# A change to a kernel

A Trainium2 kernel in raw Bass. Each change is traced through the code before it is run; then its result is given, and at the end why.

## The inputs

From the reference program:

~~~python
D_MODEL = 1024
BATCH = 1
SEQ = 512
DEPTH = 1
DEC_BATCH = 1
DEC_SEQ = 1024
PAST_LEN = 128
N_MEM = 256
GRID_W = 64
HEAD_DIM = 64
D_MIX = D_MODEL
D_SGU = D_MIX // 2
SGU_HEADS = D_SGU // HEAD_DIM
D_NA = D_MIX - D_SGU
NA_HEADS = D_NA // HEAD_DIM
D_IN = 2 * D_SGU + 3 * D_NA
CHUNK = 128
NA_KH_MAX = 8
NA_KW = 16
NA_QCOLS = 16
NA_KCOLS = 2 * NA_KW
N_COL_BLOCKS = GRID_W // NA_QCOLS
XA_HEADS = 4
XA_HEAD_DIM = 128
D_XA = XA_HEADS * XA_HEAD_DIM
N_GROUPS = 4
EXPERTS_PER_GROUP = 8
N_EXPERTS = N_GROUPS * EXPERTS_PER_GROUP
TOP_K_IN_GROUP = 2
D_EXPERT = 128
EPS = 1e-6
kernel_name = 'hymba_gmlp_natten_hmoe_encoder'
_drawn_inputs = setup_inputs
def setup_inputs(seed: int = 0) -> dict:
    key = jax.random.key(seed)
    ks = jax.random.split(key, 32)
    nrm = lambda k, shape, s: jax.random.normal(k, shape, jnp.float32) * s
    gain = lambda k, shape: 1.0 + 0.02 * jax.random.normal(k, shape, jnp.float32)
    L = DEPTH
    return {
        'x_prompt': nrm(ks[0], (BATCH, SEQ, D_MODEL), 1.0),
        'x_sample': nrm(ks[1], (DEC_BATCH, DEC_SEQ, D_MODEL), 1.0),
        'mem_prompt': nrm(ks[2], (BATCH, N_MEM, D_MODEL), 1.0),
        'mem_sample': nrm(ks[3], (DEC_BATCH, N_MEM, D_MODEL), 1.0),
        'g_mix': gain(ks[4], (L, D_MODEL)),
        'w_in': nrm(ks[5], (L, D_MODEL, D_IN), D_MODEL ** -0.5),
        'g_sgu_v': gain(ks[6], (L, D_SGU)),
        'sgu_w': nrm(ks[7], (L, SGU_HEADS, CHUNK, CHUNK), CHUNK ** -0.5),
        'sgu_b': 1.0 + nrm(ks[8], (L, SGU_HEADS, CHUNK), 0.02),
        'na_rpb': nrm(ks[9], (L, NA_HEADS, 2 * NA_KH_MAX - 1, 2 * NA_KW - 1), 0.1),
        'g_out_a': gain(ks[10], (L, D_SGU)),
        'g_out_b': gain(ks[11], (L, D_NA)),
        'w_out': nrm(ks[12], (L, D_MIX, D_MODEL), D_MIX ** -0.5),
        'g_xattn': gain(ks[13], (L, D_MODEL)),
        'g_mem': gain(ks[14], (L, D_MODEL)),
        'w_xq': nrm(ks[15], (L, D_MODEL, D_XA), D_MODEL ** -0.5),
        'w_xkv': nrm(ks[16], (L, D_MODEL, 2 * D_XA), D_MODEL ** -0.5),
        'w_xo': nrm(ks[17], (L, D_XA, D_MODEL), D_XA ** -0.5),
        'g_moe': gain(ks[18], (L, D_MODEL)),
        'w_router_group': nrm(ks[19], (L, D_MODEL, N_GROUPS), D_MODEL ** -0.5),
        'w_router_expert': nrm(ks[20], (L, D_MODEL, N_EXPERTS), D_MODEL ** -0.5),
        'w_exp_gate': nrm(ks[21], (L, N_EXPERTS, D_MODEL, D_EXPERT), D_MODEL ** -0.5),
        'w_exp_up': nrm(ks[22], (L, N_EXPERTS, D_MODEL, D_EXPERT), D_MODEL ** -0.5),
        'w_exp_down': nrm(ks[23], (L, N_EXPERTS, D_EXPERT, D_MODEL), D_EXPERT ** -0.5),
        'g_final': gain(ks[24], (D_MODEL,)),
    }
def setup_inputs(seed=0):
    import zlib
    import numpy as np
    out = dict(_drawn_inputs(seed))
    spreads = {}
    factors = {'g_sgu_v': 3.302,
     'sgu_b': 3.382,
     'g_out_a': 2.897,
     'g_out_b': 2.825,
     'g_xattn': 8.0,
     'g_mem': 5.429,
     'g_final': 8.114,
     'g_moe': 8.0}
    for name, (base, spread) in spreads.items():
        noise = np.random.default_rng([zlib.crc32(name.encode()), seed]).standard_normal(out[name].shape)
        drawn = base * np.exp(spread * noise) if base else spread * noise
        out[name] = __import__('jax').numpy.asarray(drawn.astype(out[name].dtype))
    for name, factor in factors.items():
        out[name] = (out[name] * factor).astype(out[name].dtype)
    return out
~~~

## The kernel

This version passes the check below. Parts that the changes do not touch are left out, as marked.

~~~python
import concourse.bass as bass
from concourse import mybir
from contextlib import ExitStack
F32 = mybir.dt.float32
F32R = mybir.dt.float32r
I32 = mybir.dt.int32
ALU = mybir.AluOpType
ACT = mybir.ActivationFunctionType
AX = mybir.AxisListType.X
P = 128
D = 1024
KT = D // P
SEQ_P, SEQ_S = 512, 1024
T = SEQ_P + SEQ_S
NT = T // P
CH = 512
NCH = T // CH
N_MEM = 256
HALF = 512
NH = 8
HD = 64
NPAIR = NH // 2
GW = 64
KC = 32
# ... lines 25 to 28 left out
KREL = 12
XH = 4
# ... lines 31 to 34 left out
MASKED = -1.0e30
NA_SCALE = HD ** -0.5
XA_SCALE = P ** -0.5
NA_GROUPS = [((0, 1), 4, False), ((0, 1), 0, False),
# ... lines 39 to 44 left out
def hymba_encoder(nc, a, y_prompt, y_sample):
    ctx = ExitStack()
    with ctx:
        def sem(name):
            return ctx.enter_context(nc.semaphore(name))
        def pair(name):
            return [sem(f"{name}_{j}") for j in range(2)]
        used = [0]
        def at(kb, *shape, dt=F32):
            used[0] += 1
            base = nc.sbuf_base + (-nc.sbuf_base) % 32
            return nc.alloc_sbuf_tensor_at(f"at_{kb}_{used[0]}".replace(".", "_"), [P, *shape], dt, offset=base + int(kb * 1024))[:]
        bank = [ctx.enter_context(nc.psum_tensor(f"bank{i}", [P, 512], F32)) for i in range(8)]
        def dram(name, shape, dt=F32):
            return nc.dram_tensor(name, shape, dt, kind="Internal").ap()
        y_mix = dram("y_mix", [T, 2 * HALF])
        v_att = dram("v_att", [T, HALF])
        rpb_pad = dram("rpb_pad", [NH * 15, 96])
        xn_moe = dram("xn_moe", [T, D])
        slot_tok = dram("slot_tok", [NBLK * P, 1], I32)
        y_exp = dram("y_exp", [NBLK * P, D])
        ident = at(192, P)
# ... lines 67 to 71 left out
        ms = small[:, 64:96]
        ms_eps = small[:, 96:128]
        rs = small[:, 128:160]
        na_st = small[:, 160:192]
        xa_st = small[:, 192:224]
# ... lines 77 to 88 stand in the diff
        na_bias = at(96, NPAIR, 3, KREL, KC)
        na_bias_row = at(114, NPAIR, 3, KREL, KC)
        w_qk = [at(132 + 4 * j, KT, P) for j in range(2)]
        w_qk_hi = [at(kb, KT, P, dt=F32R) for kb in (140, 194)]
        w_qk_lo = [at(132 + 4 * j, KT, P, dt=F32R) for j in range(2)]
        xT_hi = at(0, KT, T, dt=F32R)
        xT_lo = at(48, KT, T, dt=F32R)
        bias_src = at(200, 3, 15, KC)
        pad_t = at(206, 96)
        qk = at(144, NH, T)
        vals = at(0, NKG * 4, HALF)
# ... lines 100 to 103 left out
        H = at(0, NT, D)
        w_out = [at(48 + 16 * n, KT, HALF) for n in range(2)]
        w_out_hi = [at(kb, KT, HALF, dt=F32R) for kb in (80, 128)]
        w_out_lo = [at(48 + 16 * n, KT, HALF, dt=F32R) for n in range(2)]
        y_cat = [at(96 + 4 * j, D) for j in range(2)]
        x_res = [at(104 + 4 * j, D) for j in range(2)]
        y_T = [at(112 + 4 * j, KT, P) for j in range(2)]
        y_hi = [at(176 + 4 * j, KT, P, dt=F32R) for j in range(2)]
        y_lo = [at(112 + 4 * j, KT, P, dt=F32R) for j in range(2)]
        yb_junk = at(198, HALF)
        mem_in = [at(120 + 4 * j, D) for j in range(2)]
        w_xkv = at(144, KT, D)
        mem_T = at(176, KT, 4 * P)
        k_mem = at(128, XH, 4 * P)
        v_mem = at(136, 4, HALF)
        hs = [at(194 + 4 * j, D) for j in range(2)]
        w_xq = at(80, KT, HALF)
        w_xo = at(144, XH, D)
        h_T = at(176, KT, CH)
# ... lines 123 to 126 left out
        r_T = [at(168 + 4 * j, KT, P) for j in range(2)]
        w_rt = at(202, KT, NG + NE)
# ... lines 129 to 148 left out
        before = at(182.5, P)
# ... lines 150 to 155 left out
        w_gu = [at(kb, 2, KT, FE) for kb in slots_kb]
        w_dn = [at(kb + 8, D) for kb in slots_kb]
        x_g = [at(144 + 4 * j, D) for j in range(2)]
        x_gT = [at(152 + 4 * j, KT, P) for j in range(2)]
# ... lines 160 to 162 left out
        y_st = [at(164 + 4 * j, D) for j in range(2)]
        y_g = [[at(144 + 8 * j + 4 * n, D) for n in range(2)] for j in range(2)]
        out_st = [at(160 + 4 * j, D) for j in range(2)]
        gf_row = at(172, D)
        blk = ctx.enter_context(nc.Block())
        w_in_here = [sem(f"w_in_here_{n}") for n in range(3)]
        consts_here = sem("consts_here")
        sgu_w_here = sem("sgu_w_here")
        x_here = pair("x_here")
        w_qk_here = pair("w_qk_here")
        pad_here, bias_here = sem("pad_here"), sem("bias_here")
        vals_here = [sem(f"vals_here_{n}") for n in range(NKG // 2)]
        v_stored, ya_stored = pair("v_stored"), pair("ya_stored")
        na_stored = pair("na_stored")
# ... lines 177 to 183 stand in the diff
                             "mix_bias", "ya_mul", "ya_sq", "ya_eps", "ya_rs", "yan_ready"))
        att_done, att_copied = sem("att_done"), sem("att_copied")
        qk_done, qk_evac_v, qk_evac_s = pair("qk_done"), pair("qk_evac_v"), pair("qk_evac_s")
        hi_made, lo_made = sem("hi_made"), sem("lo_made")
# ... lines 188 to 192 left out
        y_here, xr_here = pair("y_here"), pair("xr_here")
        yb_ready, yt_done = pair("yb_ready"), pair("yt_done")
        yT_evac, wo_done, h_added = sem("yT_evac"), sem("wo_done"), pair("h_added")
        mem_here = pair("mem_here")
        n_sq, n_eps, n_rs, n_ready, nt_done, nt_evac = (sem(n) for n in ("n_sq", "n_eps", "n_rs", "n_ready", "nt_done", "nt_evac"))
        xn_stored = pair("xn_stored")
# ... lines 199 to 206 left out
        xg_here = pair("xg_here")
        xgt_done, xgt_evac, gu_done, e_silu, e_act, et_done, et_evac, y_done, y_evac_s, y_evac_v = (
            sem(n) for n in ("xgt_done", "xgt_evac", "gu_done", "e_silu", "e_act", "et_done", "et_evac", "y_done", "y_evac_s", "y_evac_v"))
        y_sent, all_sent, unused_filled = pair("y_sent"), sem("all_sent"), sem("unused_filled")
        f_add, f_out = sem("f_add"), sem("f_out")
        yg_here, out_sent = pair("yg_here"), pair("out_sent")
# ... lines 213 to 223 left out
        for c in range(NCH):
            nxt = []
            if c + 1 < NCH:
                stages += [("T", norms.index(("h", TPC * (c + 1) + n))) for n in range(TPC)]
                nxt = [("q", c + 1, h) for h in range(XH)]
            stages += [("S", 8 * c + s) for s in range(4)]
            for s in range(8):
                if s < len(nxt):
                    stages.append(("mm", len(groups)))
                    groups.append(nxt[s])
# ... lines 234 to 272 left out
        def expert_blocks(eng, body):
            rounds = NE // RING
            for n in range(RING):
                body(n, n // 2, n, 0, False)
            with eng.Fori(1, rounds - 1) as r:
                for n in range(RING):
                    body(RING * r + n, RING // 2 * r + n // 2, n, r, False)
            for n in range(RING):
                r = rounds - 1
                body(RING * r + n, RING // 2 * r + n // 2, n, r, n == RING - 1)
        def overflow_blocks(eng, body):
            used = eng.value_load(over_n[0:1, 0:1], min_val=0, max_val=NOVER)
            with eng.Fori(0, NOVER // 4) as i:
                for n in range(4):
                    with eng.If(used > 4 * i + n):
                        body(NE + 4 * i + n, NE // 2 + 2 * i + n // 2, n, NE // RING + i)
# ... lines 289 to 302 stand in the diff
            dve.wait_ge(hi_made, place + 1)
            nc.vector.tensor_tensor(lo, x, hi.bitcast(F32), ALU.subtract).then_inc(lo_made, 1)
        def split_products(out, terms):
            for k, (w_hi, w_lo, x_hi, x_lo) in enumerate(terms):
                nc.tensor.matmul(out, w_hi, x_hi, start=(k == 0), stop=False)
                nc.tensor.matmul(out, w_lo, x_hi, start=False, stop=False)
                last = nc.tensor.matmul(out, w_hi, x_lo, start=False, stop=(k == len(terms) - 1))
            return last
        def first_then_loop(eng, n, body):
            body(0)
            with eng.Fori(1, n) as i:
                body(i)
        def tiles(eng, body, pairs=NT // 2):
            for j in range(2):
                body(0, j, False)
            with eng.Fori(1, pairs - 1) as i:
                for j in range(2):
# ... lines 320 to 325 stand in the diff
            def column(name):
                return a[name][0].rearrange("(k p) -> p k", p=P)
            sp.dma_start(sgu_nat, a["sgu_w"][0].rearrange("h p q -> p h q")).then_inc(sgu_w_here, 16)
            sp.dma_start(g_mix, column("g_mix"), allow_slow_non_contiguous=True).then_inc(consts_here, 16)
# ... lines 330 to 336 left out
            sp.dma_start(w_uvv[1], w_in[:, :, HALF:2 * HALF]).then_inc(w_in_here[1], 16)
            sp.dma_start(w_uvv[0], w_in[:, :, 0:HALF]).then_inc(w_in_here[0], 16)
            sp.dma_start(w_uvv[2], w_in[:, :, 4 * HALF:5 * HALF]).then_inc(w_in_here[2], 16)
            rpb = a["na_rpb"][0]
            sp.wait_ge(fill_made, 1)
            sp.dma_start(pad_t[0:NH * 15, 39:55], rpb.rearrange("h r c -> (h r) c")[:, 7:23]).then_inc(pad_here, 16)
            sp.wait_ge(pad_here, 16)
            sp.dma_start(rpb_pad, pad_t[0:NH * 15, :]).then_inc(pad_here, 16)
            sp.wait_ge(pad_here, 32)
            sp.wait_ge(fill_made, 2)
            pad = rpb_pad.rearrange("(h r) c -> h r c", r=15)
            spread = 0
            for qc in range(QC):
                dst = bias_src[qc:P:QC]
                for kind in range(3):
# ... lines 352 to 354 left out
                    elif kind == 2 and qc > 8:
                        d, s = dst[:, 2, :, QC:KC], rpb[:, :, 15 - qc:31 - qc]
                    else:
                        d, s = dst[:, kind], pad[:, :, start:start + KC]
# ... lines 359 to 378 stand in the diff
            for j in range(2):
                sp.wait_ge(v_stored[j], 16 * NT // 2)
                sp.wait_ge(qk_done[j], NH // 2)
            for g in range(NKG):
# ... lines 383 to 385 left out
            for n in range(2):
                cols = a["w_out"][0][:, n * HALF:(n + 1) * HALF]
                sp.dma_start(w_out[n], cols.rearrange("(k p) n -> p k n", p=P)).then_inc(w_out_here, 16)
            def head_pair(hp):
                for g in range(NKG):
                    sp.wait_ge(o_evac, 4 * (NKG * hp + g + 1))
                    for half in range(2):
                        dst = y_mix[g * GTOK:(g + 1) * GTOK, bass.ds(HALF + (2 * hp + half) * HD, HD)]
                        sp.dma_start(dst.rearrange("(n q) d -> q n d", n=4),
                                     na_o[g % 2][half * HD:(half + 1) * HD]).then_inc(na_stored[g % 2], 16)
            first_then_loop(sp, NPAIR, head_pair)
# ... lines 397 to 399 left out
            def load_rows(i, j, x_rows):
                sp.wait_ge(yt_done[j], i)
                sp.dma_start(y_cat[j], y_mix[bass.ds((2 * i + j) * P, P)]).then_inc(y_here[j], 16)
# ... lines 403 to 415 left out
            with sp.Fori(2, NT // 2) as i:
                for j in range(2):
                    load_rows(i, j, a["x_sample"][0][bass.ds(i * GTOK - SEQ_P, GTOK)])
# ... lines 419 to 423 left out
            def load_expert(e, n, used):
                if used is not None:
                    sp.wait_ge(y_done, used)
                one = slice(e, e + 1) if isinstance(e, int) else bass.ds(e, 1)
# ... lines 428 to 435 left out
            for n in range(first_moe, len(norms)):
# ... lines 437 to 439 left out
                if t == TPC - 1:
                    sp.wait_ge(mm_done, n_groups["q", NCH - 1, XH - 1] + 1)
# ... lines 442 to 445 left out
            with sp.Fori(0, NE // RING - 1) as r:
# ... lines 447 to 449 left out
            def load_overflow(b, half, n, r):
                e = sp.value_load(over_e[0:1, bass.ds(b - NE, 1)], min_val=0, max_val=NE - 1)
# ... lines 452 to 465 left out
        def _(pool):
            xp, xsm = a["x_prompt"][0], a["x_sample"][0]
            for j in range(2):
                pool.dma_start(x_in[j], xp[j * P:(j + 1) * P]).then_inc(x_here[j], 16)
            pool.memset(neg_half, -0.5).then_inc(const_made, 1)
            pool.memset(eps, EPS).then_inc(const_made, 1)
            pool.memset(ident, 0.0).then_inc(ident_made, 1)
            pool.wait_ge(ident_made, 1)
            pool.affine_select(out=ident, in_=ident, compare_op=ALU.not_equal, fill=1.0, base=0,
                               pattern=[[-1, P]], channel_multiplier=1).then_inc(ident_made, 1)
            pool.wait_ge(const_made, 2)
            def rsqrt(col, squares, n_sq, eps_sem, n_eps, out_sem):
                pool.wait_ge(squares, n_sq)
                pool.tensor_tensor(ms_eps[:, col:col + 1], ms[:, col:col + 1], eps, ALU.add).then_inc(eps_sem, 1)
# ... lines 480 to 486 stand in the diff
            def tile_work(i, j, last, next_rows):
                t = 2 * i + j
                if j == 0:
# ... lines 490 to 500 left out
            pool.tensor_scalar(bias_src, bias_src, -1.0, 0.0, ALU.mult, ALU.add).then_inc(bias_neg, 1)
            with pool.Fori(1, NT // 2 - 1) as i:
                for j in range(2):
# ... lines 504 to 509 stand in the diff
                pool.memset(q_diag[j], 0.0).then_inc(diag_zero, 1)
            pool.wait_ge(diag_zero, 2)
            for j in range(2):
                pool.wait_ge(qk_evac_v[j], 2 * (NH // 2))
                pool.wait_ge(qk_evac_s[j], NH // 2)
# ... lines 515 to 521 left out
            first_then_loop(pool, NPAIR, head_pair)
            def rsqrt_pair(i, j):
                n = i + 1 + NT // 2
                rsqrt(j, x_sq[j], n, x_eps[j], n, x_rs[j])
            tiles(pool, lambda i, j, last: rsqrt_pair(i, j))
            for n in range(len(norms)):
                rsqrt(4 + n % 2, n_sq, n + 1, n_eps, n + 1, n_rs)
            pool.wait_ge(mm_done, n_groups["q", NCH - 1, XH - 1] + 1)
# ... lines 530 to 544 left out
            for k in range(2):
                for t in range(NT):
                    pool.indirect_dma_start(out=slot_tok, out_offset=bass.IndirectOffsetOnAxis(ap=slot[:, k, t:t + 1], axis=0),
# ... lines 548 to 553 left out
            def gather(rows, j):
                pool.indirect_dma_start(out=x_g[j], out_offset=None, in_=xn_moe,
                                        in_offset=bass.IndirectOffsetOnAxis(ap=rows, axis=0)).then_inc(xg_here[j], 16)
# ... lines 557 to 566 left out
            def gather_y(t):
                if t >= 2:
                    pool.wait_ge(f_add, 2 * (t - 1))
                for k in range(2):
                    pool.indirect_dma_start(out=y_g[t % 2][k], out_offset=None, in_=y_exp,
                                            in_offset=bass.IndirectOffsetOnAxis(ap=slot[:, k, t:t + 1], axis=0)).then_inc(yg_here[t % 2], 16)
# ... lines 573 to 575 left out
                    gather_y(t + 1)
                n = len(norms) + t
                rsqrt(4 + n % 2, n_sq, n + 1, n_eps, n + 1, n_rs)
        @blk.scalar
# ... lines 580 to 594 stand in the diff
                if not last:
                    square_x(*nxt)
                act.wait_ge(v_done, t + 1)
                act.wait_ge(vn_ready, t)
                nc.scalar.activation(v_g, bank[2][:], ACT.Gelu_apprx_tanh).then_inc(v_gelu, 1)
                act.wait_ge(v_gelu, t + 1)
                act.wait_ge(ya_sq, t)
                nc.scalar.activation(sq_junk, v_g, ACT.Square, scale=HALF ** -0.5,
                                     accum_out=ms[:, 2:3]).then_inc(v_sq, 1)
                act.wait_ge(u_done, t + 1)
# ... lines 605 to 611 stand in the diff
                act.wait_ge(att_copied, t + 1)
                act.dma_start(v_att[bass.ds(t * P, P)], v_st[j]).then_inc(v_stored[j], 16)
                act.wait_ge(ya_mul, t + 1)
                act.wait_ge(v_sq, t + 1)
                nc.scalar.activation(sq_junk, y_a, ACT.Square, scale=HALF ** -0.5,
                                     accum_out=ms[:, 3:4]).then_inc(ya_sq, 1)
                act.wait_ge(yan_ready, t + 1)
                for r in range(2):
                    dst = y_mix[bass.ds(i * GTOK, GTOK), 0:HALF].rearrange("(n r c) d -> n r c d", n=4, r=QROWS)
                    act.dma_start(dst[:, 2 * j + r], y_an[j][r * GW:(r + 1) * GW]).then_inc(ya_stored[j], 16)
            tiles(act, tile_work)
# ... lines 623 to 625 left out
            def split_w(i, j):
                act.wait_ge(w_qk_here[j], 16 * (i + 1))
                act.wait_ge(qk_done[j], i)
                make_hi(act, split_w_qk(i, j), w_qk_hi[j], w_qk[j])
            act.wait_ge(att_done, NT)
# ... lines 631 to 638 stand in the diff
                    nc.scalar.activation(qk[:, 2 * i + j, CH:2 * CH], bank[3 * j + 1][:], ACT.Copy).then_inc(qk_evac_s[j], 1)
                    if not last:
                        split_w(i + 1, j)
            channel_tiles(0)
            with act.Fori(1, NH // 2 - 1) as i:
                channel_tiles(i)
            channel_tiles(NH // 2 - 1, True)
            def head_pair(hp):
                base = NSTEP * hp
                def exps(s):
                    width = len(NA_GROUPS[s // 2][0]) * P
                    act.wait_ge(s_min, base + s + 1)
                    for n in range(2):
                        p = na_p[s % 2][:, n, 0:width]
                        nc.scalar.activation(p, p, ACT.Exp, bias=na_st[:, 2 * (s % 2) + n:2 * (s % 2) + n + 1], scale=-1.0,
                                             accum_out=na_st[:, 4 + 2 * (s % 2) + n:5 + 2 * (s % 2) + n]).then_inc(p_exp, 1)
                def evac_pT(s):
# ... lines 656 to 658 left out
                    nc.scalar.activation(na_pT[s % 2][:, 0, 0:width], bank[4][:, 0:width], ACT.Copy).then_inc(pt_evac_s, 1)
# ... lines 660 to 666 left out
            make_hi(act, split_w_out(0), w_out_hi[0], w_out[0])
            with act.Fori(1, NPAIR) as hp:
                head_pair(hp)
            def square_y(i, j):
                act.wait_ge(y_here[j], 16 * (i + 1))
                act.wait_ge(x_sq[1 - j], NT // 2 + i + j)
                nc.scalar.activation(yb_junk, y_cat[j][:, HALF:], ACT.Square, scale=HALF ** -0.5,
                                     accum_out=ms[:, j:j + 1]).then_inc(x_sq[j], 1)
            def split_y_tile(i, j):
# ... lines 676 to 691 stand in the diff
            def wait_source(eng, n):
                kind, t = norms[n]
                if kind == "mem":
                    eng.wait_ge(mem_here[n % 2], 16 * (n // 2 + 1))
                elif kind == "h":
                    eng.wait_ge(h_added[t % 2], 2 * (t // 2 + 1))
                else:
                    eng.wait_ge(mm_evac, n_groups["xo", t, 1] + 1)
            act.wait_ge(x_sq[1], NT)
            for what, n in order:
                if what == "pre":
# ... lines 703 to 708 left out
                    nc.scalar.activation(hs[n % 2], source(n), ACT.Square, scale=D ** -0.5,
                                         accum_out=ms[:, 4 + n % 2:5 + n % 2]).then_inc(n_sq, 1)
                elif what == "S":
# ... lines 712 to 714 left out
                    for h in range(2):
                        k = 2 * (n % 4) + h
                        nc.scalar.activation(p_x[n % 4][:, h], bank[6 + n % 2][:, h * N_MEM:(h + 1) * N_MEM], ACT.Exp,
                                             bias=xa_st[:, 8 + k:9 + k], scale=XA_SCALE,
                                             accum_out=xa_st[:, 16 + k:17 + k]).then_inc(px_exp, 1)
                elif what == "PT":
# ... lines 721 to 724 left out
                    nc.scalar.activation(pT_x[:, 2 * hp:2 * hp + 2, :, t * P:(t + 1) * P],
                                         bank[2 + n % 2][:].rearrange("p (h m t) -> p h m t", h=2, m=2), ACT.Copy).then_inc(ptx_evac, 1)
# ... lines 727 to 730 left out
            def expert(b, half, n, r, last=False):
# ... lines 732 to 735 left out
                nc.scalar.activation(y_st[n % 2][:, 0:HALF], bank[5][:], ACT.Copy).then_inc(y_evac_s, 1)
                act.wait_ge(y_evac_s, b + 1)
                act.wait_ge(y_evac_v, b + 1)
                act.dma_start(y_exp[bass.ds(b * P, P)], y_st[n % 2]).then_inc(y_sent[n % 2], 16)
# ... lines 740 to 746 left out
            nc.scalar.activation(xa_st[:, 0:1], xa_st[:, 0:1], ACT.Copy).then_inc(all_sent, 1)
            for t in range(NT):
# ... lines 749 to 751 left out
                n = len(norms) + t
                nc.scalar.activation(out_st[t % 2], H[:, t], ACT.Square, scale=D ** -0.5,
                                     accum_out=ms[:, 4 + n % 2:5 + n % 2]).then_inc(n_sq, 1)
        @blk.vector
# ... lines 756 to 762 stand in the diff
                nc.vector.tensor_copy(sgu_wT[:, 4 * n:4 * n + 4], bank[n][:].rearrange("p (h q) -> p h q", h=4)).then_inc(sgu_evac, 1)
# ... lines 764 to 780 stand in the diff
                if not last:
                    scale_x(*nxt)
                dve.wait_ge(v_rs, t + 1)
                dve.wait_ge(mix_done, t)
                nc.vector.scalar_tensor_tensor(v_n, v_g, rs[:, 2:3], gv_row, ALU.mult, ALU.mult).then_inc(vn_ready, 1)
                if not last:
                    evac_xT(*nxt)
                dve.wait_ge(mix_done, t + 1)
                dve.wait_ge(ya_mul, t)
                nc.vector.tensor_tensor(mixed.rearrange("p (h d) -> p h d", h=NH), bank[5][:].rearrange("p (h d) -> p h d", h=NH),
                                        sgu_b.unsqueeze(2).to_broadcast([P, NH, HD]), ALU.add).then_inc(mix_bias, 1)
# ... lines 792 to 794 left out
                nc.vector.tensor_tensor(y_a, mixed, u_g, ALU.mult).then_inc(ya_mul, 1)
                dve.wait_ge(ya_rs, t + 1)
                dve.wait_ge(ya_stored[j], 32 * i)
                nc.vector.tensor_scalar(y_an[j], y_a, rs[:, 3:4], None, ALU.mult).then_inc(yan_ready, 1)
            tiles(dve, tile_work)
            for j in range(2):
                dve.wait_ge(ya_stored[j], 16 * 2 * NT // 2)
                dve.wait_ge(v_stored[j], 16 * NT // 2)
            def split_w(i, j):
                make_lo(dve, split_w_qk(i, j), w_qk_lo[j], w_qk[j], w_qk_hi[j])
# ... lines 805 to 812 stand in the diff
                    for n in (0, 2):
                        nc.vector.tensor_copy(qk[:, 2 * i + j, n * CH:(n + 1) * CH], bank[3 * j + n][:]).then_inc(qk_evac_v[j], 1)
                    if not last:
                        split_w(i + 1, j)
            channel_tiles(0)
            with dve.Fori(1, NH // 2 - 1) as i:
                channel_tiles(i)
            channel_tiles(NH // 2 - 1, True)
            dve.wait_ge(bias_here, 16 * 3 * QC + 16 * 2 * NH * QROWS)
            def head_pair(hp):
                base = NSTEP * hp
                def scores(s):
                    keys, first, row_masked = NA_GROUPS[s // 2]
                    width = len(keys) * P
                    kind = s % 2
                    bias = (na_bias_row if row_masked else na_bias)[:, hp, kind:kind + 2, first:first + width // KC]
                    for n in range(2):
# ... lines 830 to 832 left out
                        nc.vector.scalar_tensor_tensor(
                            na_p[s % 2][:, n, 0:width].rearrange("p (r c) -> p r c", c=KC),
                            bank[2 * (s % 2) + n][:, 0:width].rearrange("p (r c) -> p r c", c=KC), -NA_SCALE,
                            bias[:, n], ALU.mult, ALU.add).then_inc(s_biased, 1)
# ... lines 837 to 846 left out
                def evac_o(s):
# ... lines 848 to 852 left out
                    for half in range(2):
# ... lines 854 to 856 left out
                        nc.vector.tensor_tensor(na_o[g % 2][rows, 2 * (s % 2):2 * (s % 2) + 2], o, r, ALU.mult).then_inc(o_evac, 1)
# ... lines 858 to 865 left out
            make_lo(dve, split_w_out(0), w_out_lo[0], w_out[0], w_out_hi[0])
            with dve.Fori(1, NPAIR) as hp:
                head_pair(hp)
            def scale_y(i, j):
                dve.wait_ge(x_rs[j], NT // 2 + i + 1)
                nc.vector.tensor_scalar(y_cat[j][:, HALF:], y_cat[j][:, HALF:], rs[:, j:j + 1], None, ALU.mult).then_inc(yb_ready[j], 1)
            def gain_evac(dst, n, gain, done):
                g = gain[:, 4 * n:4 * n + 4].unsqueeze(2).to_broadcast([P, 4, P])
                nc.vector.tensor_tensor(dst, bank[n][:].rearrange("p (k t) -> p k t", k=4), g, ALU.mult).then_inc(done, 1)
            def evac_yT(i, j):
                dve.wait_ge(yt_done[j], i + 1)
                dve.wait_ge(wo_done, 2 * i)
                for n in range(2):
# ... lines 879 to 901 stand in the diff
                    src = mem_in[n % 2] if norms[n][0] == "mem" else H[:, norms[n][1]]
                    nc.vector.tensor_scalar(hs[n % 2], src, rs[:, 4 + n % 2:5 + n % 2], None, ALU.mult).then_inc(n_ready, 1)
                elif what == "T":
                    kind, t = norms[n]
# ... lines 906 to 918 left out
                elif what == "mm":
# ... lines 920 to 922 left out
                    if kind == "xo":
                        t, half = which
                        cols = slice(half * HALF, (half + 1) * HALF)
# ... lines 926 to 932 left out
                elif what == "S":
# ... lines 934 to 939 left out
                    nc.vector.tensor_scalar(xa_st[:, 8 + k:10 + k], xa_st[:, k:k + 2], -XA_SCALE, None, ALU.mult).then_inc(sx_neg, 1)
                elif what == "px":
# ... lines 942 to 946 left out
                    nc.vector.tensor_tensor(p_x[n % 4], p_x[n % 4], r, ALU.mult).then_inc(px_ready, 1)
            done = [0]
            def step(ins):
                done[0] += 1
                ins.then_inc(route, 1)
                dve.wait_ge(route, done[0])
            def over_tokens(v, n):
                return v.unsqueeze(2).to_broadcast([P, NT, n])
            def first_max(out, scores, peak, order_of, tmp, best):
                n = scores.shape[-1]
                step(nc.vector.tensor_tensor(tmp, scores, over_tokens(peak, n), ALU.is_equal))
                step(nc.vector.tensor_tensor(tmp, tmp, order_of.unsqueeze(1).to_broadcast([P, NT, n]), ALU.mult))
# ... lines 959 to 1029 left out
            def expert(b, half, n, r, ahead):
# ... lines 1031 to 1033 left out
                nc.vector.tensor_tensor(act_e[n % 2], silu_g, bank[2][:, FE:2 * FE], ALU.mult).then_inc(e_act, 1)
# ... lines 1035 to 1038 left out
                nc.vector.tensor_copy(y_st[n % 2][:, HALF:], bank[6][:]).then_inc(y_evac_v, 1)
# ... lines 1040 to 1046 left out
            def add_experts(t):
                dve.wait_ge(yg_here[t % 2], 32 * (t // 2 + 1))
                for k in range(2):
                    if k == 1:
                        dve.wait_ge(f_add, 2 * t + 1)
                    nc.vector.scalar_tensor_tensor(H[:, t], y_g[t % 2][k], gate[:, k, t:t + 1], H[:, t], ALU.mult, ALU.add).then_inc(f_add, 1)
            add_experts(0)
            for t in range(NT):
# ... lines 1055 to 1058 left out
                nc.vector.scalar_tensor_tensor(out_st[t % 2], H[:, t], rs[:, 4 + n % 2:5 + n % 2], gf_row, ALU.mult, ALU.mult).then_inc(f_out, 1)
        @blk.tensor
        def _(pe):
            def transposes(banks, src, blocks, done, waits=()):
                for s, w in waits:
                    pe.wait_ge(s, w)
                for k in range(blocks):
                    last = nc.tensor.transpose(banks[k // 4][:, (k % 4) * P:(k % 4 + 1) * P], src(k), ident)
                last.then_inc(done, 1)
            pe.wait_ge(ident_made, 2)
            pe.wait_ge(sgu_w_here, 16)
            for n in range(2):
                for h in range(4 * n, 4 * n + 4):
                    last = nc.tensor.transpose(bank[n][:, (h % 4) * P:(h % 4 + 1) * P], sgu_nat[:, h], ident)
                last.then_inc(sgu_t, 1)
            pe.wait_ge(sgu_evac, 2)
            def transpose_x(i, j):
# ... lines 1076 to 1104 stand in the diff
                    mm = nc.tensor.matmul(bank[5][:, h * HD:(h + 1) * HD], sgu_wT[:, h], v_n[:, h * HD:(h + 1) * HD],
# ... lines 1106 to 1113 stand in the diff
                for j in range(2):
                    pe.wait_ge(lo_made, split_w_qk(i, j) + 1)
                    pe.wait_ge(qk_evac_v[j], 2 * i)
# ... lines 1117 to 1122 stand in the diff
            first_then_loop(pe, NH // 2, channel_tiles)
            for j in range(2):
                pe.wait_ge(qk_evac_v[j], NH)
                pe.wait_ge(qk_evac_s[j], NH // 2)
            def head_pair(hp):
# ... lines 1128 to 1141 left out
                def transpose_p(s):
# ... lines 1143 to 1146 left out
                    for n in range(2):
                        for k in range(nk):
                            last = nc.tensor.transpose(bank[4 + n][:, k * P:(k + 1) * P], na_p[s % 2][:, n, k * P:(k + 1) * P], ident)
                    last.then_inc(pt_done, 1)
                def values(s):
# ... lines 1152 to 1157 left out
                    for n in range(2):
                        for k, kg in enumerate(keys):
                            last = nc.tensor.matmul(bank[6 + s % 2][:, n * P:(n + 1) * P], na_pT[s % 2][:, n, k * P:(k + 1) * P],
                                                    vals[:, 4 * kg + 2 * (s % 2) + n, bass.ds(hp * P, P)],
# ... lines 1162 to 1170 left out
            first_then_loop(pe, NPAIR, head_pair)
            for j in range(2):
                pe.wait_ge(na_stored[j], 16 * 2 * NPAIR * NKG // 2)
            def transpose_y(i, j):
                pe.wait_ge(yb_ready[j], i + 1)
                pe.wait_ge(yT_evac, 2 * (2 * i + j))
                for k in range(KT):
                    last = nc.tensor.transpose(bank[k // 4][:, (k % 4) * P:(k % 4 + 1) * P], y_cat[j][:, k * P:(k + 1) * P], ident)
                last.then_inc(yt_done[j], 1)
            transpose_y(0, 0)
            def out_tile(i, j, last):
                if j == 0:
                    transpose_y(i, 1)
                elif not last:
                    transpose_y(i + 1, 0)
                t = 2 * i + j
                pe.wait_ge(lo_made, split_y(t) + 1)
                pe.wait_ge(h_added[j], 2 * i)
                for n in range(2):
                    mm = split_products(bank[2 + 2 * j + n][:], [(y_hi[j][:, k], y_lo[j][:, k], w_out_hi[n][:, k], w_out_lo[n][:, k])
                                                                 for k in range(KT)])
                mm.then_inc(wo_done, 1)
# ... lines 1193 to 1262 left out
            pe.wait_ge(ptx_evac, 8 * NCH)
# ... lines 1264 to 1267 left out
            nc.tensor.transpose(bank[2][:, 0:NBLK], slot_rows_f[0:NBLK], ident[0:NBLK, 0:NBLK]).then_inc(rows_T, 1)
# ... lines 1269 to 1275 left out
            def expert(b, half, n, r, ahead):
# ... lines 1277 to 1284 left out
                nc.tensor.transpose(bank[4][:, 0:P], act_e[n % 2], ident).then_inc(et_done, 1)
# ... lines 1286 to 1315 left out
~~~

## The check

Each version is built for the chip and then run in the instruction-level simulator with its race detector on. The run must end, and the outputs must be finite and agree with the reference within bounds. A version can fail by a data race, a semaphore race, a deadlock, NaN or inf, wrong values, a read of memory that it has not written, or a refusal by the build. The simulator fills memory that was never written with NaN and refuses most reads of bytes that still belong to an earlier tile. The race detector takes semaphore waits and drains, with what follows from them, as order. Queue order serves between TensorE's matmuls and transposes, except in the row-tile case below; on another engine it does not order a compute instruction's write after an earlier compute instruction's read, whatever the distance. It also counts as data races, when nothing orders them, two engines on one PSUM bank and 32-partition quadrant, reads included; two matmuls from different row tiles of one tiling mode into one bank and quadrant; and two Pool instructions in which different Q7 cores both read or both write the same 16 partitions, the cores being counted from each operand's start partition. A wait on an engine's compute instruction covers its earlier compute instructions. Most reads of SBUF or PSUM bytes last written under another tensor's name are refused, padding included.

## Change 1, to the kernel above

~~~diff
--- before.py
+++ after.py
@@ -77,12 +77,15 @@
         w_uvv = [at(16 * n, KT, HALF) for n in range(3)]
         xT = at(48, KT, T)
         x_in = [at(144 + 4 * j, D) for j in range(2)]
-        xs = [at(152 + 4 * j, D) for j in range(2)]
-        xf = [at(160 + 4 * j, KT, P) for j in range(2)]
+        w_uvv_lo = [at(16 * n, KT, HALF, dt=F32R) for n in range(3)]
+        w_uvv_hi = [at(96 + 16 * n, KT, HALF, dt=F32R) for n in range(3)]
+        x_hi = [at(152 + 4 * j, KT, P, dt=F32R) for j in range(2)]
+        x_lo = [at(160 + 4 * j, KT, P, dt=F32R) for j in range(2)]
         v_g, v_n, u_g, mixed, y_a = (at(168 + 2 * n, HALF) for n in range(5))
         y_an = [at(178 + 2 * j, HALF) for j in range(2)]
         v_st = [at(182 + 2 * j, HALF) for j in range(2)]
         sq_junk = at(186, HALF)
+        x_junk0, x_junk = at(168, D), at(188, D)
         sgu_nat = at(188, NH, P)
         sgu_wT = at(194, NH, P)
         gv_row = at(198, HALF)
@@ -177,7 +180,6 @@
         const_made, ident_made, fill_made, bias_neg = (sem(n) for n in ("const_made", "ident_made", "fill_made", "bias_neg"))
         x_sq, x_eps, x_rs, xs_ready, xt_done = (pair(n) for n in ("x_sq", "x_eps", "x_rs", "xs_ready", "xt_done"))
         xf_evac = sem("xf_evac")
-        xT_copied = pair("xT_copied")
         sgu_t, sgu_evac = sem("sgu_t"), sem("sgu_evac")
         v_done, u_done, v_gelu, u_gelu, v_sq, v_eps, v_rs, vn_ready, mix_done, mix_bias, ya_mul, ya_sq, ya_eps, ya_rs, yan_ready = (
             sem(n) for n in ("v_done", "u_done", "v_gelu", "u_gelu", "v_sq", "v_eps", "v_rs", "vn_ready", "mix_done",
@@ -289,14 +291,19 @@
         NSTEP = 2 * NKG
         def na_steps():
             return [(2 * g + n, g, (2 * n, 2 * n + 1)) for g in range(NKG) for n in range(2)]
+        W_UVV_PLACE = {1: 0, 0: 2, 2: 3}
+        def split_x(t):
+            return 1 if isinstance(t, int) and t == 0 else 3 + t
         def split_xT(n):
-            return n
+            return 3 + NT + (0 if n == 0 else n + 1)
         def split_w_qk(i, j):
-            return NCH + 2 * i + j
+            if isinstance(i, int) and i == 0 and j == 0:
+                return split_xT(0) + 1
+            return 3 + NT + NCH + 2 * i + j
         def split_w_out(n):
-            return NCH + NH + n
+            return 3 + NT + NCH + NH + n
         def split_y(t):
-            return NCH + NH + 2 + t
+            return 3 + NT + NCH + NH + 2 + t
         def make_hi(act, place, hi, x):
             nc.scalar.activation(hi, x, ACT.Copy).then_inc(hi_made, 1)
         def make_lo(dve, place, lo, x, hi):
@@ -320,6 +327,14 @@
                     body(i, j, False)
             for j in range(2):
                 body(pairs - 1, j, j == 1)
+        def out_tiles(eng, body):
+            for j in range(2):
+                body(0, j, False, False)
+            with eng.Fori(1, NT // 2 - 1) as i:
+                for j in range(2):
+                    body(i, j, False, False)
+            for j in range(2):
+                body(NT // 2 - 1, j, j == 1, True)
         @blk.sync
         def _(sp):
             w_in = a["w_in"][0].rearrange("(k p) n -> p k n", p=P)
@@ -359,20 +374,27 @@
                     sp.dma_start(d, s).then_inc(bias_here, 16)
                     spread += 16
             sp.wait_ge(bias_here, spread)
-            sp.wait_ge(bias_neg, 1)
-            sp.wait_ge(fill_made, 3)
-            for h in range(NH):
+            def channel_tiles(i):
+                for j in range(2):
+                    sp.wait_ge(qk_done[j], i)
+                    sp.dma_start(w_qk[j], w_in[:, :, bass.ds(2 * HALF + (2 * i + j) * P, P)]).then_inc(w_qk_here[j], 16)
+            def spread_bias(h):
                 for qr in range(QROWS):
                     p0 = (h % 2) * HD + qr * QC
                     src = bias_src[h * QC:(h + 1) * QC]
                     sp.dma_start(na_bias[p0:p0 + QC, h // 2], src[:, :, 3 - qr:15 - qr]).then_inc(bias_here, 16)
                     sp.dma_start(na_bias_row[p0:p0 + QC, h // 2, :, qr:qr + 8], src[:, :, 3:11]).then_inc(bias_here, 16)
-            def channel_tiles(i):
-                for j in range(2):
-                    sp.wait_ge(qk_done[j], i)
-                    sp.dma_start(w_qk[j], w_in[:, :, bass.ds(2 * HALF + (2 * i + j) * P, P)]).then_inc(w_qk_here[j], 16)
-            first_then_loop(sp, NH // 2, channel_tiles)
-            sp.wait_ge(fill_made, 4)
+            sp.wait_ge(att_done, NT)
+            channel_tiles(0)
+            sp.wait_ge(bias_neg, 2)
+            for h in range(NH // 2):
+                spread_bias(h)
+            channel_tiles(1)
+            for h in range(NH // 2, NH):
+                spread_bias(h)
+            with sp.Fori(2, NH // 2) as i:
+                channel_tiles(i)
+            sp.wait_ge(fill_made, 3)
             for b in range(NE, NBLK):
                 sp.dma_start(y_exp[b * P:(b + 1) * P].rearrange("p (a c) -> p a c", c=256),
                              zeros.unsqueeze(1).to_broadcast([P, D // 256, 256])).then_inc(unused_filled, 16)
@@ -480,7 +502,7 @@
                 pool.wait_ge(eps_sem, n_eps)
                 pool.tensor_tensor(rs[:, col:col + 1], ms_eps[:, col:col + 1], neg_half, ALU.pow).then_inc(out_sem, 1)
             def load_x(rows, i, j):
-                pool.wait_ge(xs_ready[j], i)
+                pool.wait_ge(xt_done[j], i)
                 pool.dma_start(x_in[j], rows).then_inc(x_here[j], 16)
             def norm_x(i, j):
                 rsqrt(j, x_sq[j], i + 1, x_eps[j], i + 1, x_rs[j])
@@ -504,6 +526,8 @@
                     tile_work(i, j, False, lambda j: xsm[bass.ds((2 * (i + 1) + j) * P - SEQ_P, P)])
             for j in range(2):
                 tile_work(NT // 2 - 1, j, j == 1, None)
+            pool.wait_ge(att_done, NT)
+            pool.memset(na_bias_row, -MASKED).then_inc(bias_neg, 1)
             for j in range(2):
                 pool.wait_ge(qk_done[j], NH // 2)
             for j in range(2):
@@ -580,15 +604,25 @@
         def _(act):
             def square_x(i, j):
                 act.wait_ge(x_here[j], 16 * (i + 1))
-                act.wait_ge(xt_done[j], i)
-                nc.scalar.activation(xs[j], x_in[j], ACT.Square, scale=D ** -0.5,
-                                     accum_out=ms[:, j:j + 1]).then_inc(x_sq[j], 1)
-            def copy_xT(i, j):
+                first = isinstance(i, int) and i == 0 and j == 0
+                if not first:
+                    act.wait_ge(sgu_t, 2)
+                    act.wait_ge(x_sq[1 - j], i + j)
+                nc.scalar.activation(x_junk0 if first else x_junk, x_in[j], ACT.Square,
+                                     scale=D ** -0.5, accum_out=ms[:, j:j + 1]).then_inc(x_sq[j], 1)
+            def split_w_in(n):
+                act.wait_ge(w_in_here[n], 16)
+                make_hi(act, W_UVV_PLACE[n], w_uvv_hi[n], w_uvv[n])
+            def split_x_tile(i, j):
                 t = 2 * i + j
                 act.wait_ge(xf_evac, 2 * (t + 1))
-                nc.scalar.activation(xT[:, :, bass.ds(t * P, P)], xf[j], ACT.Copy).then_inc(xT_copied[j], 1)
+                act.wait_ge(att_done, 2 * i)
+                make_hi(act, split_x(t), x_hi[j], xT[:, :, bass.ds(t * P, P)])
             square_x(0, 0)
-            copy_xT(0, 0)
+            split_w_in(1)
+            split_x_tile(0, 0)
+            split_w_in(0)
+            split_w_in(2)
             def tile_work(i, j, last):
                 t = 2 * i + j
                 nxt = (i, 1) if j == 0 else (i + 1, 0)
@@ -605,7 +639,7 @@
                 act.wait_ge(ya_mul, t)
                 nc.scalar.activation(u_g, bank[3][:], ACT.Gelu_apprx_tanh).then_inc(u_gelu, 1)
                 if not last:
-                    copy_xT(*nxt)
+                    split_x_tile(*nxt)
                 act.wait_ge(att_done, t + 1)
                 act.wait_ge(v_stored[j], 16 * i)
                 nc.scalar.activation(v_st[j], bank[4][:], ACT.Copy).then_inc(att_copied, 1)
@@ -631,8 +665,9 @@
             act.wait_ge(mix_done, NT)
             for n in range(NCH):
                 make_hi(act, split_xT(n), xT_hi[:, :, n * CH:(n + 1) * CH], xT[:, :, n * CH:(n + 1) * CH])
-            for j in range(2):
-                split_w(0, j)
+                if n == 0:
+                    split_w(0, 0)
+            split_w(0, 1)
             def channel_tiles(i, last=False):
                 for j in range(2):
                     act.wait_ge(qk_done[j], i + 1)
@@ -676,16 +711,17 @@
                 t = 2 * i + j
                 act.wait_ge(yT_evac, 2 * (t + 1))
                 make_hi(act, split_y(t), y_hi[j], y_T[j])
-            square_y(0, 0)
+            for j in range(2):
+                square_y(0, j)
             act.wait_ge(pt_done, NPAIR * NSTEP)
             make_hi(act, split_w_out(1), w_out_hi[1], w_out[1])
             split_y_tile(0, 0)
-            def out_tile(i, j, last):
+            def out_tile(i, j, last, last_pair):
+                if not last_pair:
+                    square_y(i + 1, j)
                 if not last:
-                    nxt = (i, 1) if j == 0 else (i + 1, 0)
-                    square_y(*nxt)
-                    split_y_tile(*nxt)
-            tiles(act, out_tile)
+                    split_y_tile(*((i, 1) if j == 0 else (i + 1, 0)))
+            out_tiles(act, out_tile)
             def source(n):
                 kind, t = norms[n]
                 return mem_in[n % 2] if kind == "mem" else H[:, t]
@@ -756,7 +792,6 @@
         def _(dve):
             nc.vector.memset(pad_t, MASKED).then_inc(fill_made, 1)
             nc.vector.memset(bias_src, MASKED).then_inc(fill_made, 1)
-            nc.vector.memset(na_bias_row, -MASKED).then_inc(fill_made, 1)
             nc.vector.memset(zeros, 0.0).then_inc(fill_made, 1)
             for n in range(2):
                 dve.wait_ge(sgu_t, n + 1)
@@ -764,17 +799,23 @@
             dve.wait_ge(consts_here, 16 * 8)
             def scale_x(i, j):
                 dve.wait_ge(x_rs[j], i + 1)
-                nc.vector.tensor_scalar(xs[j], x_in[j], rs[:, j:j + 1], None, ALU.mult).then_inc(xs_ready[j], 1)
+                nc.vector.tensor_scalar(x_in[j], x_in[j], rs[:, j:j + 1], None, ALU.mult).then_inc(xs_ready[j], 1)
             def evac_xT(i, j):
                 dve.wait_ge(xt_done[j], i + 1)
-                dve.wait_ge(att_done, 2 * i)
-                dve.wait_ge(xT_copied[j], i)
+                t = 2 * i + j
                 for n in range(2):
                     g = g_mix[:, 4 * n:4 * n + 4].unsqueeze(2).to_broadcast([P, 4, P])
-                    nc.vector.tensor_tensor(xf[j][:, 4 * n:4 * n + 4], bank[n][:].rearrange("p (k t) -> p k t", k=4), g,
+                    nc.vector.tensor_tensor(xT[:, 4 * n:4 * n + 4, bass.ds(t * P, P)], bank[n][:].rearrange("p (k t) -> p k t", k=4), g,
                                             ALU.mult).then_inc(xf_evac, 1)
+                dve.wait_ge(att_done, 2 * i)
+                make_lo(dve, split_x(t), x_lo[j], xT[:, :, bass.ds(t * P, P)], x_hi[j])
+            def split_w_in(n):
+                make_lo(dve, W_UVV_PLACE[n], w_uvv_lo[n], w_uvv[n], w_uvv_hi[n])
             scale_x(0, 0)
+            split_w_in(1)
             evac_xT(0, 0)
+            split_w_in(0)
+            split_w_in(2)
             def tile_work(i, j, last):
                 t = 2 * i + j
                 nxt = (i, 1) if j == 0 else (i + 1, 0)
@@ -805,8 +846,9 @@
             for n in range(NCH):
                 c = slice(n * CH, (n + 1) * CH)
                 make_lo(dve, split_xT(n), xT_lo[:, :, c], xT[:, :, c], xT_hi[:, :, c])
-            for j in range(2):
-                split_w(0, j)
+                if n == 0:
+                    split_w(0, 0)
+            split_w(0, 1)
             def channel_tiles(i, last=False):
                 for j in range(2):
                     dve.wait_ge(qk_done[j], i + 1)
@@ -879,23 +921,25 @@
                     gain_evac(y_T[j][:, 4 * n:4 * n + 4], n, g_out, yT_evac)
             def split_y_tile(i, j):
                 make_lo(dve, split_y(2 * i + j), y_lo[j], y_T[j], y_hi[j])
-            scale_y(0, 0)
+            for j in range(2):
+                scale_y(0, j)
             evac_yT(0, 0)
             make_lo(dve, split_w_out(1), w_out_lo[1], w_out[1], w_out_hi[1])
             split_y_tile(0, 0)
-            def add_rows(i, j, last):
+            def add_rows(i, j, last, last_pair):
                 if not last:
                     nxt = (i, 1) if j == 0 else (i + 1, 0)
-                    scale_y(*nxt)
                     evac_yT(*nxt)
                     split_y_tile(*nxt)
+                if not last_pair:
+                    scale_y(i + 1, j)
                 t = 2 * i + j
                 dve.wait_ge(wo_done, t + 1)
                 dve.wait_ge(xr_here[j], 32 * (i + 1))
                 for n in range(2):
                     cols = slice(n * HALF, (n + 1) * HALF)
                     nc.vector.tensor_tensor(H[:, t, cols], bank[2 + 2 * j + n][:], x_res[j][:, cols], ALU.add).then_inc(h_added[j], 1)
-            tiles(dve, add_rows)
+            out_tiles(dve, add_rows)
             for what, n in order:
                 if what == "pre":
                     dve.wait_ge(n_rs, n + 1)
@@ -1076,29 +1120,30 @@
                 pe.wait_ge(xs_ready[j], i + 1)
                 pe.wait_ge(xf_evac, 2 * (2 * i + j))
                 for k in range(KT):
-                    last = nc.tensor.transpose(bank[k // 4][:, (k % 4) * P:(k % 4 + 1) * P], xs[j][:, k * P:(k + 1) * P], ident)
+                    last = nc.tensor.transpose(bank[k // 4][:, (k % 4) * P:(k % 4 + 1) * P], x_in[j][:, k * P:(k + 1) * P], ident)
                 last.then_inc(xt_done[j], 1)
-            def project(i, j, out, w, done):
-                for k in range(KT):
-                    last = nc.tensor.matmul(out[:], xf[j][:, k], w[:, k], start=(k == 0), stop=(k == KT - 1))
-                last.then_inc(done, 1)
+            def project(i, j, out, n, done):
+                split_products(out[:], [(x_hi[j][:, k], x_lo[j][:, k], w_uvv_hi[n][:, k], w_uvv_lo[n][:, k])
+                                        for k in range(KT)]).then_inc(done, 1)
             transpose_x(0, 0)
             def tile_work(i, j, last):
                 t = 2 * i + j
-                pe.wait_ge(xf_evac, 2 * (t + 1))
-                pe.wait_ge(w_in_here[1], 16)
+                first = isinstance(t, int) and t == 0
+                pe.wait_ge(lo_made, split_x(t) + 1)
                 pe.wait_ge(v_gelu, t)
-                project(i, j, bank[2], w_uvv[1], v_done)
-                pe.wait_ge(w_in_here[0], 16)
+                project(i, j, bank[2], 1, v_done)
+                if first:
+                    pe.wait_ge(lo_made, W_UVV_PLACE[0] + 1)
                 pe.wait_ge(u_gelu, t)
-                project(i, j, bank[3], w_uvv[0], u_done)
+                project(i, j, bank[3], 0, u_done)
                 if j == 0:
                     transpose_x(i, 1)
                 elif not last:
                     transpose_x(i + 1, 0)
-                pe.wait_ge(w_in_here[2], 16)
+                if first:
+                    pe.wait_ge(lo_made, W_UVV_PLACE[2] + 1)
                 pe.wait_ge(att_copied, t)
-                project(i, j, bank[4], w_uvv[2], att_done)
+                project(i, j, bank[4], 2, att_done)
                 pe.wait_ge(vn_ready, t + 1)
                 pe.wait_ge(mix_bias, t)
                 for h in range(NH):
@@ -1106,8 +1151,6 @@
                                           start=True, stop=True)
                 mm.then_inc(mix_done, 1)
             tiles(pe, tile_work)
-            for j in range(2):
-                pe.wait_ge(xT_copied[j], NT // 2)
             pe.wait_ge(mix_bias, NT)
             pe.wait_ge(att_copied, NT)
             def channel_tiles(i):
@@ -1117,6 +1160,8 @@
                     pe.wait_ge(qk_evac_s[j], i)
                     for n in range(NCH):
                         c = slice(n * CH, (n + 1) * CH)
+                        if isinstance(i, int) and i == 0 and j == 0:
+                            pe.wait_ge(lo_made, split_xT(n) + 1)
                         last = split_products(bank[3 * j + n][:], [(w_qk_hi[j][:, k], w_qk_lo[j][:, k], xT_hi[:, k, c], xT_lo[:, k, c])
                                                                    for k in range(KT)])
                     last.then_inc(qk_done[j], 1)
~~~

### Trace

1. Diff in order.
 - Layout: `xs`, `xf` go; `w_uvv_lo` (0, 16, 32), `w_uvv_hi` (96, 112, 128), `x_hi` (152, 156), `x_lo` (160, 164), `x_junk0` (168), `x_junk` (188) come.
 - Semaphore `xT_copied` goes.
 - Split places are renumbered; `W_UVV_PLACE` and `split_x` are added.
 - `out_tiles` is added.
 - Sync: `w_qk` loads interleave with `spread_bias`; new waits are `att_done` NT, `bias_neg` 2, `fill_made` 3.
 - Pool: `load_x` waits `xt_done`; the `na_bias_row` memset moves here.
 - Scalar: new `square_x`, `split_w_in`, `split_x_tile`; xT/w_qk splits reordered; `square_y` runs one pair ahead.
 - Vector: in-place `scale_x`, `evac_xT` into `xT` plus a lo split, reordered splits, `scale_y` ahead.
 - Tensor: `project` becomes split products; `lo_made` waits are added.

2. Bytes. `w_uvv_hi` is 3 x 16 KiB, 96 to 144. It lies over `na_bias` (4·3·12·32·4 = 18 KiB, 96 to 114), `na_bias_row` (114 to 132), `w_qk` (132 to 140) and `w_qk_hi[0]` (140 to 144). `x_in` ends at 152, `x_hi` at 160, `x_lo` at 168, where `v_g` begins. `x_junk` (188 to 192) is exactly `sgu_nat` and stops at `ident`. `x_junk0` covers `v_g` and `v_n`. No total grows.

3. Do the places match the real increment order? Scalar issues w1 (0), x0 (1), w0 (2), w2 (3), then x1 to x11 as 3+t = 4 to 14. Next come xT0 = 3+12 = 15, `split_w(0,0)` = 16, xT1 = 15+2 = 17, xT2 = 18, `split_w(0,1)` = 3+12+3+1 = 19, then (1,0) = 20 up to (3,1) = 25. `split_w_out(0)` = 26, then 27, and `split_y(0)` = 28. Vector issues the same sequence. In a `Fori`, `t` is a register expression of at least 2, so `3 + t` is the correct branch. The numbering agrees.

4. Start-up, for a cycle. Scalar: `square_x(0,0)`, hi w1, then `xf_evac` ≥ 2. Vector: `scale_x(0,0)` on `x_rs`, lo w1 on `hi_made` 1, `evac_xT` on `xt_done[0]` 1, giving `xf_evac` 2, then `hi_made` 2. PE transposes after `sgu_evac` 2 and `xs_ready` 1. None of these needs a later item. PE tile 0 waits `lo_made` 2, 3 and 4 before projections 1, 0 and 2, and each covers its weight. For t = 1 it waits 5, above all weights.

5. Steady tile, t' = 3 preparing t = 4 (i = 2, j = 0). Vector writes `xT` for t = 4, then waits `att_done` ≥ 4, meaning PE finished tile 3. PE's tile 3 att projection follows `transpose_x(2,0)`, which needs `xs_ready[0]` 3 and `xf_evac` ≥ 6, the previous tile's evacuation. It also needs `att_copied` ≥ 3. Vector issued `scale_x(2,0)` at the start of this tile. Scalar waits the same `att_done` 4 before its own `att_copied` 4, and PE does not need that value yet. No cycle. For j = 1, `att_done` ≥ 2i equals the last user t-2 finished, so `x_hi` and `x_lo` are free. At i = 5, j = 1 the wait is 10 and tile 9 is the former user.

6. Could in-place `x_in` race? Scalar's square is read through `x_sq`, Pool's `x_rs`, then Vector writes. PE reads after `xs_ready`. The refill waits `xt_done[j]` ≥ i, so tile (i-1, j) has been transposed. The removed `act.wait_ge(xt_done[j], i)` is now implied by `x_here[j]` 16(i+1), since the DMA followed that wait. `ms` and `rs` columns are reused behind the same chain. The exact place of `load_x` within Pool's `tile_work` is left out. For a load of (i+1, j) within tile (i, j), the transpose of (i, j) belongs to PE's preceding tile, so it needs nothing Pool does later.

7. Junk buffers. `x_junk` over `sgu_nat`: `act.wait_ge(sgu_t, 2)` orders PE's reads first. Write after write on Scalar: `x_sq[1 - j]` ≥ i+j; (0,1) waits `x_sq[0]` 1, (1,0) waits `x_sq[1]` 1. Both are the immediately previous square. `x_junk0` precedes `v_g` through `v_done` 1, which stands behind `lo_made`, `xs_ready`, `x_rs` and `x_sq`. `v_g` and `v_n` are rewritten under their own names before being read.

8. Weight splits in place: lo reads `w_uvv` and writes the same addresses after `hi_made`, so Scalar's read is finished and the DMA is covered through it. PE reads under the lo and hi names. For PE operands, `x_hi[j][:, k]` is 128 columns stationary and `w_uvv_hi[n][:, k]` is 512 moving, one bank. Three products make hi·hi, lo·hi and hi·lo, with start only on the first and stop only on the last.

9. Release of 96 to 144. Pool's memset of `na_bias_row` waits `att_done` NT = 12. Sync waits 12 before loading `w_qk`, and `bias_neg` 2 before `spread_bias`. That value covers both the negated `bias_src` and the fill. Vector's own reads of `w_uvv_hi` are before the `lo_made` that PE waited for. `zeros` becomes the third fill and Sync's wait became 3. Waits in the omitted Pool lines on `fill_made` cannot be judged.

10. Does Sync block? `channel_tiles(0)` needs nothing beyond `att_done`. `bias_neg` 2 is issued before Pool waits on `qk_done`. `channel_tiles(1)` needs `qk_done[j]` 1, for which both first weights are loaded. The total of `bias_here` is unchanged, and the spread increments come only after Pool's negation. The Vector wait is for the full sum.

11. xT phase. PE (0,0) waits `lo_made` 17, then 16, 18 and 19 for the three chunks; (0,1) waits 20. Each chunk is covered. The removed `xT_copied` waits also protected banks 0 and 1: the last evacuation on Vector precedes lo of x11, which PE waited for. Scalar's reads of banks 2 to 4 are covered by `att_copied` NT. `qk` over x_hi, x_lo and the junk is written after `qk_done`, behind all those accesses. `xT_hi` at 0 to 48 follows `mix_done` NT, so `w_uvv_lo` is dead.

12. Output stage. Squares run (0,0), (0,1), (1,0), and so on, so `x_sq[1-j]` ≥ NT/2+i+j is still the predecessor and Pool keeps that order. Scalar in tile (0,0) needs `y_here[0]` 32, whose load needs `yt_done[0]` 1, already done. In tile (0,1) `y_here[1]` 32 needs `yt_done[1]` 1, from PE's start of tile (0,0). If the unseen residual load holds Sync on `h_added[0]` 2, Vector's tile (0,0) supplies it without needing that square. Last pair: `last_pair` stops both at i = 5, twelve squares and twelve scales. `yb_ready` for tile (i+1, j) is set before PE's transpose. No cycle appears, and `y_cat` is overwritten only after `yt_done`.

13. Forecast. No printed fault is found. The riskiest access is the reuse of 96 to 144 KiB by the hi weights, closed by the `att_done` NT waits on Sync, Pool and Scalar. The remaining doubt lies in omitted Pool and Sync lines. A pass is expected.

Verdict before the run: it passes the check (chance of passing: 85 in 100).

### Result

The version passed the check.

## Why change 1 passed

A near version deadlocked:

~~~text
DeadlockException: Deadlock detected!
simulate(): machine quiescent with 9 timeline(s) still parked — deadlock:
  Core 0: DVE waits for PL, PL waits for ACT, ACT waits for DVE.
  The program has branches, so an instruction said to be still to come may never run.
  Core 0: DVE is stuck at I-4122 (TensorScalarPtr, kernel.py:913): x_rs_1 (Sem129) is 6 and must be >= 7. PL I-1304 (TensorTensor, kernel.py:503) would add 1, but comes 1 instruction after I-1302, where PL is stuck; 2 more instructions would add to it.
[cut]
~~~

From that version to this one:

~~~diff
--- before.py
+++ after.py
@@ -712,9 +712,9 @@
                 act.wait_ge(yT_evac, 2 * (t + 1))
                 make_hi(act, split_y(t), y_hi[j], y_T[j])
-            square_y(0, 0)
+            for j in range(2):
+                square_y(0, j)
             act.wait_ge(pt_done, NPAIR * NSTEP)
             make_hi(act, split_w_out(1), w_out_hi[1], w_out[1])
             split_y_tile(0, 0)
-            square_y(0, 1)
             def out_tile(i, j, last, last_pair):
                 if not last_pair:
~~~

The easiest place to break was the start of the output stage, where squares and scales now run ahead. Vector issues `scale_y(0, j)` for both `j`, then `evac_yT(0, 0)`. The second scale waits `x_rs[1]` ≥ NT/2 + 0 + 1 = 7, which Pool raises only after `square_y(0, 1)`. Here Scalar runs `for j in range(2): square_y(0, j)` before `split_y_tile(0, 0)`, whose `act.wait_ge(yT_evac, 2 * (t + 1))` needs Vector's evacuation. The square itself needs `y_here[1]` 16 and `x_sq[0]` 7, neither of which needs `scale_y(0, 1)`.

The near version put `square_y(0, 1)` after `split_y_tile(0, 0)`. Scalar then waited for `yT_evac` 2, Vector stood before it at `scale_y(0, 1)`, and Pool waited (likely on `x_sq[1]`) for the square behind Scalar. The message shows that ring, DVE to PL to ACT to DVE, with `x_rs_1` at 6 and 7 needed.

The deciding rule comes from the code and the message: each engine meets its waits in issue order, so an instruction cannot supply a value from behind a wait that depends on it. The simulator pass says nothing further about the chip.

The trace in hindsight. The forecast was right, but no step decided the riskiest place. Step 12 checked later pairs, the order of squares and the counts of twelve, and said "No cycle appears". It never set Scalar's prologue, `square_y(0, 1)` before `split_y_tile(0, 0)`, against Vector's `scale_y(0, 1)` before `evac_yT(0, 0)`. Step 13 named the 96 to 144 KiB reuse as riskiest instead.

Step 5 is false in "needs `xs_ready[0]` 3 and `xf_evac` ≥ 6": for i = 2, j = 0 the wait is 2·4 = 8, tile 3's evacuation. Its finding of no cycle still holds.

Step 6 (where `load_x` stands), step 9 (other `fill_made` waits) and step 12 (residual load) rested on left-out lines; the pass settles them for the simulator.

To carry over. When a software pipeline's prologue is moved one pair ahead on several engines, compare the prologue order engine by engine: each producer must stand before any wait that its consumer's engine satisfies only after consuming it.
